# A change to a kernel

A Trainium2 kernel in Tile. Each change is traced through the code before it is run; then its result is given, and at the end why.

## The inputs

From the reference program:

~~~python
D_MODEL = 1024
BATCH = 1
SEQ = 128
DEPTH = 2
DEC_BATCH = 1
DEC_SEQ = 1024
PAST_LEN = 128
GRID_W = 64
N_MIXERS = 2
N_HYENA = (DEPTH + 1) // 2
N_ATTN = DEPTH // 2
N_HEADS = 8
HEAD_DIM = D_MODEL // (2 * N_HEADS)
V_DIM = 2 * HEAD_DIM
ROPE_THETA = 10000.0
ROT_FREQS = HEAD_DIM // 4
Q_BLOCK = 128
HYENA_ORDER = 2
SHORT_W = 3
EMB_BANDS = 16
EMB_DIM = 1 + 2 * EMB_BANDS
FILTER_HIDDEN = 64
DECAY_TARGET = 1e-2
DECAY_PCT_SHORT = 0.3
DECAY_PCT_LONG = 1.5
D_FF = 2816
EPS = 1e-6
kernel_name = "hyena_diffattn_prefix_dit_step"
_drawn_inputs = setup_inputs
def setup_inputs(seed: int = 0) -> dict:
    key = jax.random.key(seed)
    ks = iter(jax.random.split(key, 40))
    D = D_MODEL
    def nrm(shape, s):
        return jax.random.normal(next(ks), shape, jnp.float32) * s
    return {
        "x_prompt": nrm((BATCH, SEQ, D), 1.0),
        "x_sample": nrm((DEC_BATCH, DEC_SEQ, D), 1.0),
        "cache_k": nrm((DEC_BATCH, N_ATTN, N_HEADS, PAST_LEN, V_DIM), 1.0),
        "cache_v": nrm((DEC_BATCH, N_ATTN, N_HEADS, PAST_LEN, V_DIM), 1.0),
        "c": nrm((DEC_BATCH, D), 1.0),
        "c_ctx": nrm((D,), 1.0),
        "w_ada": nrm((DEPTH, D, 6 * D), 0.5 * D ** -0.5),
        "b_ada": nrm((DEPTH, 6 * D), 0.01),
        "norm_w": 1.0 + nrm((DEPTH, 4, D), 0.05),
        "hy_w_in": nrm((N_HYENA, D, 3 * D), D ** -0.5),
        "hy_b_in": nrm((N_HYENA, 3 * D), 0.01),
        "hy_w_short": nrm((N_HYENA, SHORT_W, 3 * D), SHORT_W ** -0.5),
        "hy_b_short": nrm((N_HYENA, 3 * D), 0.01),
        "hy_f_w1": nrm((N_HYENA, EMB_DIM, FILTER_HIDDEN), EMB_DIM ** -0.5),
        "hy_f_b1": nrm((N_HYENA, FILTER_HIDDEN), 0.1),
        "hy_f_freq": 1.0 + nrm((N_HYENA, FILTER_HIDDEN), 0.05),
        "hy_f_w2": nrm((N_HYENA, FILTER_HIDDEN, FILTER_HIDDEN), FILTER_HIDDEN ** -0.5),
        "hy_f_b2": nrm((N_HYENA, FILTER_HIDDEN), 0.1),
        "hy_f_w3": nrm((N_HYENA, FILTER_HIDDEN, 2 * D), FILTER_HIDDEN ** -0.5),
        "hy_d_bias": nrm((N_HYENA, D), 0.5),
        "hy_w_out": nrm((N_HYENA, D, D), D ** -0.5),
        "hy_b_out": nrm((N_HYENA, D), 0.01),
        "at_w_qkv": nrm((N_ATTN, D, 3 * D), D ** -0.5),
        "at_w_out": nrm((N_ATTN, D, D), D ** -0.5),
        "at_lambda_q1": nrm((N_ATTN, HEAD_DIM), 0.1),
        "at_lambda_k1": nrm((N_ATTN, HEAD_DIM), 0.1),
        "at_lambda_q2": nrm((N_ATTN, HEAD_DIM), 0.1),
        "at_lambda_k2": nrm((N_ATTN, HEAD_DIM), 0.1),
        "at_subln": 1.0 + nrm((N_ATTN, V_DIM), 0.05),
        "ffn_w_up": nrm((DEPTH, D, 2 * D_FF), D ** -0.5),
        "ffn_w_dw": nrm((DEPTH, 3, 2 * D_FF), 3 ** -0.5),
        "ffn_b_dw": nrm((DEPTH, 2 * D_FF), 0.01),
        "ffn_w_down": nrm((DEPTH, D_FF, D), D_FF ** -0.5),
    }
def setup_inputs(seed=0):
    import zlib
    import numpy as np
    out = dict(_drawn_inputs(seed))
    spreads = {}
    factors = {'cache_k': 2.743,
     'hy_b_in': 8.0,
     'hy_b_short': 7.797,
     'hy_f_freq': 3.536,
     'hy_b_out': 62.226,
     'at_lambda_q1': 8.0,
     'at_lambda_k1': 8.0,
     'at_subln': 17.127,
     'ffn_b_dw': 8.0}
    for name, (base, spread) in spreads.items():
        noise = np.random.default_rng([zlib.crc32(name.encode()), seed]).standard_normal(out[name].shape)
        drawn = base * np.exp(spread * noise) if base else spread * noise
        out[name] = __import__('jax').numpy.asarray(drawn.astype(out[name].dtype))
    for name, factor in factors.items():
        out[name] = (out[name] * factor).astype(out[name].dtype)
    return out
~~~

## The kernel

This version passes the check below. Parts that the changes do not touch are left out, as marked.

~~~python
import math
from contextlib import ExitStack
import numpy as np
import concourse.bass as bass
import concourse.tile as tile
from concourse import mybir
from concourse._compat import with_exitstack
F32 = mybir.dt.float32
F32R = mybir.dt.float32r
AF = mybir.ActivationFunctionType
ALU = mybir.AluOpType
AX = mybir.AxisListType
P = 128
D = 1024
KT = 8
NT = 9
# ... lines 17 to 22 left out
UOFF = (0, 385, 769)
HOFF = ((1, 130, 258), (1, 129, 257), (1, 129, 257))
HALO = {2: (1, 127, 0), 3: (0, 0, 386), 5: (2, 127, 0), 6: (1, 0, 385)}
def run(gen):
    for _ in gen:
        pass
@with_exitstack
def tile_step(ctx: ExitStack, tc: tile.TileContext, a: dict, stages=("hy", "ffn0", "attn", "ffn1")):
    nc = tc.nc
    pe, act, dve, pool, sync = nc.tensor, nc.scalar, nc.vector, nc.gpsimd, nc.sync
    cst = ctx.enter_context(tc.tile_pool(name="cst", bufs=1))
    sb = ctx.enter_context(tc.tile_pool(name="sb", bufs=1))
    psp = ctx.enter_context(tc.tile_pool(name="psp", bufs=1, space=bass.MemoryType.PSUM))
    banks = psp.tile([P, 8, 512], F32, name="banks")
    cnt = [0]
    def nm(s):
        cnt[0] += 1
        return f"{s}{cnt[0]}"
    def bt(shape, name="b", dtype=F32):
        return sb.tile([P] + list(shape), dtype, tag="b", bufs=23, name=nm(name))
    def st(shape, name="s", dtype=F32):
        return sb.tile([P] + list(shape), dtype, tag="s", bufs=10, name=nm(name))
    def ht(name="h"):
        return sb.tile([P, KT, 388], F32R, tag="h", bufs=6, name=nm(name))
    def sm(name="sm"):
        return sb.tile([P, 1], F32, tag="sm", bufs=24, name=nm(name))
    def et(shape, name="e", dtype=F32):
        return sb.tile([P] + list(shape), dtype, tag="e", bufs=4, name=nm(name))
    order = list(range(8))
    where = {}
    def ps(name="ps", pin=False):
        b = order.pop(0)
# ... lines 55 to 57 left out
        else:
            order.append(b)
        return t
    def unpin(t):
        order.append(where.pop(id(t))[0])
    def f(ap):
        return ap.bitcast(F32)
# ... lines 65 to 68 left out
    x_d = [tc.dram_tile((P, D), F32, name=f"x_d{t}") for t in range(NT)]
    m_d = [[tc.dram_tile((4, D), F32, name=f"m_d{l}_{q}") for q in range(6)] for l in range(2)]
# ... lines 71 to 85 left out
    class Pipe:
        def __init__(self, items):
            self.todo, self.live = iter(items), []
        def step(self, start=1):
            for g in list(self.live):
                if next(g, self) is self:
                    self.live.remove(g)
            for _ in range(start):
                g = next(self.todo, None)
                if g is not None:
                    next(g)
                    self.live.append(g)
# ... lines 98 to 107 left out
    def ada_cols(l, qs, lead, late, mk=bt):
        pt = ps("adac", True)
        v = pt[:, 0:2 * len(qs) * KT].rearrange("p (n c) -> p n c", c=2)
        raw, turn, n_ = [], [], 8 * len(qs)
        for n in range(n_ + lead):
            if n < n_:
                raw.append(mk([4, 256], "adac"))
                sync.dma_start(raw[-1], a["w_ada"][l, 4 * qs[0] + n // 2, :, 4 * (n % 2):4 * (n % 2) + 4, :])
            if n >= lead:
                i, h = divmod(n - lead, 2)
                w = raw.pop(0)
# ... lines 119 to 124 left out
                if n - lead & 3 == 3:
# ... lines 126 to 128 left out
                    turn.append((n, i // 2, r))
                while turn and (n >= turn[0][0] + late or n == n_ + lead - 1):
                    _, j, r = turn.pop(0)
# ... lines 132 to 135 left out
    def new_ab():
        return sb.tile([P, 2, 2, KT], F32, tag="ab", bufs=2, name=nm("ab"))
# ... lines 138 to 151 left out
    def ada_item(l, n, h, box, lead, ab):
        raw = bt([4, 256], "adar")
        sync.dma_start(raw, a["w_ada"][l, n, :, 4 * h:4 * h + 4, :])
# ... lines 155 to 157 left out
        for _ in range(lead):
            yield
        ws = halves(raw, bt, [4, 256], True)
        del raw
# ... lines 162 to 165 left out
        for k in range(4):
            for i, w in enumerate(ws):
# ... lines 168 to 174 left out
        dve.tensor_tensor(out=m4, in0=pt[0:4, 0:256], in1=box.pop("b4"), op=ALU.add)
        unpin(box.pop("pt"))
# ... lines 177 to 194 left out
    def ada_rows(l, qs, mcol):
        cb = [bt([D], "cb") for _ in range(2)]
# ... lines 197 to 211 left out
        for n, (q, k) in enumerate(todo):
# ... lines 213 to 224 left out
    def ab_from(l, which, mcol):
        ab = sb.tile([P, 2, 2, KT], F32, tag="ab", bufs=2, name=nm("ab"))
# ... lines 227 to 240 left out
    def g_steps(l, which, halves=False):
        wp = bt([D], "wp")
        sync.dma_start(wp, a["norm_w"][l, 2 * which + 1:2 * which + 2, :].partition_broadcast(P))
        gs, g2 = [bt([D], "G") for _ in range(2)], []
        src = m_d[l][3 * which + 2]
        for c in range(2):
            sync.dma_start(gs[c], src[c:c + 1, :].partition_broadcast(P))
            if halves:
                g2.append(bt([D], "g2"))
                sync.dma_start(g2[c], src[c + 2:c + 3, :].partition_broadcast(P))
        for g in gs:
            yield
            if halves:
                dve.tensor_tensor(out=g, in0=g, in1=g2.pop(0), op=ALU.add)
            dve.scalar_tensor_tensor(out=g, in0=g, scalar=32.0, in1=wp, op0=ALU.mult, op1=ALU.mult)
        yield gs
    def make_g(*args):
        *_, gs = g_steps(*args)
        return gs
    def inv_norm(ss, more):
        v = sm("v")
        if more is None:
            pool.tensor_scalar(v, ss, D * EPS, None, ALU.add)
        else:
            pool.tensor_scalar(v, ss, more, D * EPS, ALU.add, ALU.add)
        r = sm("r")
        pool.tensor_tensor(out=r, in0=v, in1=mhalf, op=ALU.pow)
        return r
    def new_h():
        return {}
    def get_h(hs, c):
        if c not in hs:
            hi, lo = ht("hi"), ht("lo")
            hs[c] = (hi, lo)
            for t in (hi, lo):
                if c == 0:
# ... lines 277 to 280 left out
        return hs[c]
# ... lines 282 to 288 left out
    def prenorm(T, x, ab, hs, halo=True):
# ... lines 290 to 306 left out
        hi, lo = get_h(hs, c)
# ... lines 308 to 310 left out
        if halo and T in HALO:
            c2, j, col = HALO[T]
            for s, d in zip((hi, lo), get_h(hs, c2)):
                dve.tensor_copy(d[:, :, col:col + 1], f(s[:, :, o + j:o + j + 1]))
        yield
    def load_x(T, src=None):
        x = et([D], "x")
        sync.dma_start(x, x_d[T] if src is None else src)
        return x
    def postnorm(T, x, acc, gs, out=None):
# ... lines 321 to 326 left out
        for h in range(2):
            dve.scalar_tensor_tensor(out=junk[:, 512 * h:512 * h + 512], in0=acc[h], scalar=r,
                                     in1=gs[kind][:, 512 * h:512 * h + 512], op0=ALU.mult, op1=ALU.mult)
        yield
        dst, n = x_d[T] if out is None else out, 2 if T == NT - 1 else 1
        for h in range(n):
            r = slice(D // n * h, D // n * (h + 1))
# ... lines 334 to 336 left out
    def advance(queue, n=1):
        if n < 0:
            while queue:
                run(queue.pop(0))
        i = 0
        while i < min(n, len(queue)):
            if next(queue[i], queue) is queue:
                queue.pop(i)
            else:
                i += 1
    class Ahead:
        def __init__(self, *parts):
            self.parts = list(parts)
        def step(self, upto=None):
            while self.parts and (upto is None or upto > 0):
                self.parts.pop(0)()
                upto = None if upto is None else upto - 1
# ... lines 354 to 356 left out
    def ffn(l, hs, gs, nxt, queue, extra=iter(()), late=(), after=None):
        steps = [(c, s) for c in range(3) for s in range(NJ)]
        NG = len(steps)
        raw, spl, hid, accs = {}, {}, {}, {}
        def load(g, parts=range(3)):
            if g < NG:
                s = steps[g][1]
                for i in parts:
                    raw[g, i] = bt([KT, P], "wr")
                    sync.dma_start(raw[g, i], a["ffn_up"][l, s, :, i] if i < 2 else a["ffn_down"][l, s])
        def split_w(g, i):
            if g < NG:
                spl[g, i] = halves(raw.pop((g, i)), bt, [KT, P])
        def up(g, i):
# ... lines 371 to 373 left out
            wh, wl = spl.pop((g, i))
            hh, hl = hs[c]
# ... lines 376 to 399 left out
        def down(*gs):
            c, s0 = steps[gs[0]]
            if s0 == 0:
                accs[c] = [[ps("acc", True) for _ in range(2)] for _ in range(3)]
            parts = []
            for g in gs:
                hh, hl = hid.pop(g)
                wh, wl = (w.rearrange("p k m -> p (k m)") for w in spl.pop((g, 2)))
                parts += [(hh, wh), (hh, wl), (hl, wh)]
            seq = [(i, n, h) for i in range(3) for n in range(len(parts)) for h in range(2)]
            if len(gs) > 1:
                seq.sort(key=lambda x: (2, x[2], x[1]) if x[0] == 2 else (x[1] // (len(parts) - 3), x[0]))
            for i, n, h in seq:
                o = OFFS[c][i]
                s_, w_ = parts[n]
                pe.matmul(accs[c][i][h], s_[:, o:o + P], w_[:, 512 * h:512 * h + 512],
                          start=s0 == 0 and n == 0, stop=steps[gs[-1]][1] == NJ - 1 and n == len(parts) - 1)
        def tail(c):
            posts, xs = [], [load_x(3 * c + i) for i in range(3)]
            for i, x in enumerate(xs):
                T = 3 * c + i
                gen = postnorm(T, x, accs[c][i], gs, to_out(T) if nxt is None else None)
                next(gen)
                if c == 2 and nxt is None:
                    run(gen)
                for t in accs[c][i]:
                    unpin(t)
                posts.append(gen)
            accs.pop(c)
            if c < 2:
                queue.extend(posts)
                if late != ():
                    late.extend(nxt(3 * c + i, None) for i in range(3))
                elif nxt is not None:
                    queue.extend(nxt(3 * c + i, x) for i, x in enumerate(xs))
                return
            pres = [] if nxt is None else [nxt(3 * c + i, x) for i, x in enumerate(xs)]
            for g in posts:
                run(g)
            if after:
                after.step()
            for g in pres:
                next(g)
# ... lines 443 to 497 left out
    def fwd8(A, B, out):
# ... lines 499 to 503 left out
        AB = cplx("fAB")
# ... lines 505 to 514 left out
        Pp, Q = AB[:, 0], AB[:, 1]
# ... lines 516 to 549 left out
    def hyena():
        hs = {}
# ... lines 552 to 564 left out
        def consts():
            sync.dma_start(hvec, a["hy_vec"])
            yield
            dve.memset(z2, 0.0)
            dve.tensor_scalar(nbin, hvec[:, :, 0], -1.0, None, MUL)
            t = st([24], "hvt")
            tt(t, hvec[:, :, 1], hvec[:, :, 2], ADD)
            tt(t, t, hvec[:, :, 3], ADD)
            tt(t, t, hvec[:, :, 0], MUL)
            tt(hvec[:, :, 4], hvec[:, :, 4], t, ADD)
# ... lines 575 to 704 left out
        class Conv:
# ... lines 706 to 713 left out
            def turn(self, room):
                self.u = bt([8, P], "uT")
                for g in range(2):
                    pt = ps("ut")
                    for i in range(4):
                        pe.transpose(pt[:, i * P:(i + 1) * P], self.v[:, 4 * g + i, :], ident)
                    act.activation(self.u[:, 4 * g:4 * g + 4, :], pt.rearrange("p (r n) -> p r n", r=4), AF.Copy)
                pt = ps("utp") if room is None else room
                pe.transpose(pt[:, P:2 * P], self.vp, ident)
                self.uq = st([P], "uTp")
                act.activation(self.uq, pt[:, P:2 * P], AF.Copy)
                self.v = self.vp = None
# ... lines 726 to 785 left out
            def gate(self):
# ... lines 787 to 793 left out
                pool.dma_start(yx_d[1:NT, :, self.j, :].rearrange("t p n -> p t n"),
# ... lines 795 to 814 left out
        raw, spl = {}, {}
        def load_w(i):
            if i < NW:
                j, i3 = divmod(i, 3)
                raw[i] = bt([KT, P], "wr")
                sync.dma_start(raw[i], a["hy_in"][PARTS[i3] * KT + j])
        def split_w(i):
            if i < NW:
                spl[i] = halves(raw.pop(i), bt, [KT, P], i > 2)
        def group(i, c):
            n = NCOL[c]
            wh, wl = spl[i]
            hh, hl = hs[c]
# ... lines 828 to 848 left out
        def main(filt, pipe, starts, between, tail):
            prev = conv = old = None
            for j in range(KT):
                last = j == KT - 1
                d, new, done, nf = {}, None, [0] * 3, None
                for s in range(9):
# ... lines 855 to 859 left out
                    done[i3] += 1
                    if done[i3] == 3:
                        spl.pop(i)
                    if prev is not None:
# ... lines 864 to 870 left out
                    elif c == 1:
                        split_w(i + 1)
                    elif c == 2:
                        load_w(i + 2)
                    pipe.step(starts(j, s))
                    if s == (7 if j == 0 else 6):
                        new = Conv(j, filt, {0: d[2], 1: d[0], 2: d[1]})
# ... lines 878 to 880 left out
                    if s == (6 if last else 7):
                        if conv and last:
                            conv.back()
                        new.turn(None)
                        if conv and not last:
                            conv.back()
                    elif s == (7 if last else 8):
                        new.base()
# ... lines 889 to 901 left out
                    elif s < 4 and conv:
                        conv.mul(s - 2)
                    elif s < 6 and conv:
                        conv.gather(s - 4)
                    if last:
                        if s in (6, 7):
                            filt.spread(s - 6)
                        if s == 8:
                            conv.gate()
                            between(j, 9)
                            new.spread()
# ... lines 913 to 921 left out
                old, conv, filt = conv, new, nf
            short(*prev)
            del prev, pt, d, old, new
            hs.clear()
            return tail(conv, pipe, mats)
        return hs, consts, load_mats, filter_mlp, Filter, load_w, split_w, main, yx_d
    LAM_INIT = 0.8 - 0.6 * math.exp(-0.3)
    NKS = D + P
    def attention(hs):
# ... lines 931 to 934 left out
        qd = [tc.dram_tile((2, P, D), F32, name=f"qd{j}") for j in range(KT)]
        kd = [tc.dram_tile((2, P, D), F32, name=f"kd{j}") for j in range(KT)]
        kcd = [tc.dram_tile((2, P, P), F32, name=f"kcd{j}") for j in range(KT)]
# ... lines 938 to 943 left out
        def consts():
            lt = bt([4, 64], "lt")
            sync.dma_start(lt, a["at_lam"].partition_broadcast(P).rearrange("p o (i d) -> p (o i) d", i=4))
            sync.dma_start(subl, a["at_subln"].rearrange("o d -> d o"))
            yield
            tt(lt[:, 0:4:2], lt[:, 0:4:2], lt[:, 1:4:2], MUL)
            r2 = sb.tile([P, 2], F32, tag="r2", bufs=1, name=nm("r2"))
            dve.tensor_reduce(out=r2, in_=lt[:, 0:4:2], axis=AX.X, op=ADD)
            yield
            act.activation(r2, r2, AF.Exp)
            yield
            tt(lamc, r2[:, 1:2], r2[:, 0:1], SUB)
            dve.tensor_scalar(lamc, lamc, -LAM_INIT, None, ADD)
            dve.tensor_scalar(subl, subl, (1.0 - LAM_INIT) * math.sqrt(P), None, MUL)
            dve.memset(epsc, P * EPS)
        ORDER = [(p, j) for j in range(KT - 2) for p in (0, 1, 2)]
        ORDER = ORDER[:-1] + [(p, j) for j in (KT - 2, KT - 1) for p in (0, 1)] + [(2, j) for j in range(KT - 3, KT)]
        raw, spl, prompt = {}, {}, {}
        class Context:
            def __init__(self, j, q):
                self.j, self.q = j, q
            def weights(self, k):
                pt = [ps("cs")[:, 0:P] for _ in range(2)]
                for m in range(2):
                    r = slice(64 * m, 64 * m + 64)
                    pe.matmul(pt[m], self.q[r], k[r], start=True, stop=True)
                del self.q
                self.t = bt([7, P], "ctx")
                mx, l, e = [sm("mx") for _ in range(2)], [sm("l") for _ in range(2)], [self.t[:, m] for m in range(2)]
# ... lines 973 to 977 left out
            def turn(self):
                pt = ps("ct")
                pe.transpose(pt[:, 0:P], self.t[:, 0], ident)
                act.activation(self.t[:, 2], pt[:, 0:P], AF.Copy)
            def rest(self):
                o = self.t[:, 4]
                pt = ps("co")
                pe.matmul(pt[:, 0:P], self.t[:, 2], self.t[:, 3], start=True, stop=True)
                act.activation(o, pt[:, 0:P], AF.Copy)
                r = norm_rows(o, self.el, self.t[:, 5])
                yield
                yield
                act.activation(o, o, AF.Copy, scale=r)
                yield
                pt = ps("coT")
                pe.transpose(pt[:, 0:P], o, ident)
                act.activation(self.t[:, 6], pt[:, 0:P], AF.Copy, scale=subl)
                pool.dma_start(ot_d[0][0][:, self.j], self.t[:, 6])
                del prompt[self.j], self.t
# ... lines 997 to 1010 left out
        def load_w(i):
            if i < len(ORDER):
                p, j = ORDER[i]
                raw[i] = bt([KT, P], "wr")
                sync.dma_start(raw[i], a["at_qkv"][p * KT + j])
        def split_w(i):
            if i < len(ORDER):
                spl[i] = halves(raw.pop(i), bt, [KT, P])
        def finish(i, d):
            p, j = ORDER[i]
            xs, xp = d
            if p < 2:
# ... lines 1023 to 1029 left out
                if p == 0:
                    prompt[j] = Context(j, xp)
                yield
                if p == 1:
                    prompt[j].weights(xp)
# ... lines 1035 to 1040 left out
                    act.activation(ck, pt[:, P:2 * P], AF.Copy)
                    split(ckh, ckl, ck)
                    pool.dma_start(a["new_k"][j], kt)
                    pool.dma_start(kcd[j][0], f(ckh))
                    pool.dma_start(kcd[j][1], f(ckl))
                yield
                yield
                if p == 1:
                    prompt[j].turn()
                tt(xs, xs, rope[0], MUL)
                tt(rot, rot, rope[1], MUL)
                tt(xs, xs, rot, ADD)
                yield
                hi, lo = et([D], "qh", F32R), et([D], "ql", F32R)
                split(hi, lo, xs)
                dst = (qd, kd)[p][j]
                pool.dma_start(dst[0], f(hi))
                pool.dma_start(dst[1], f(lo))
            else:
                context = prompt[j]
                yield
                v, vp = bt([8, P], "v"), context.t[:, 3]
                for g in range(2):
                    pt = ps("vt")
                    for q in range(4):
                        o = (4 * g + q) * P
                        pe.transpose(pt[:, q * P:(q + 1) * P], xs[:, o:o + P], ident)
                    act.activation(v[:, 4 * g:4 * g + 4], pt.rearrange("p (q n) -> p q n", q=4), AF.Copy)
                pt = ps("vpt")
                pe.transpose(pt[:, 0:P], xp, ident)
                act.activation(vp, pt[:, 0:P], AF.Copy)
                pool.dma_start(a["new_v"][j], vp)
                pool.dma_start(vd[j], v)
                del v, vp, xs, xp, d
                yield
                yield
                yield from context.rest()
        def project(queue):
            last = len(ORDER)
            runs = [range(3)] + [range(i, i + 1) for i in range(3, last - 3)] + [range(last - 3, last)]
            seq = [(i, c) for r in runs for c in range(3) for i in r]
            ahead.step()
            load_w(3)
            const = consts()
            pend, out, done = [], {}, [0] * last
            for n, (i, c) in enumerate(seq):
                p, j = ORDER[i]
                wh, wl = spl[i]
                if c == 2:
                    advance(queue, -1)
                if i not in out:
                    out[i] = bt([D], "xs"), st([P], "xp")
                xs, xp = out[i]
                hh, hl = hs[c]
# ... lines 1095 to 1111 left out
                elif i < last - 3:
# ... lines 1113 to 1117 left out
                        load_w(i + 2 + c)
                advance(queue, 2 if n else 0)
                if n == 3:
                    load_rope()
                if n > 3:
                    next(const, None)
                pend = [q for q in pend if next(q, q) is not q]
                done[i] += 1
                if done[i] == 3:
                    spl.pop(i)
                    pend.append(finish(i, out.pop(i)))
                    next(pend[-1])
                del wh, wl, xs, xp, hh, hl
                if n >= len(seq) - 6 and n % 3 == 2:
                    hs.pop((n - len(seq) + 6) // 3)
                    if n == len(seq) - 1 - 3:
                        load_head(0)
            hs.clear()
            next(pend[-1])
            late.extend(pend)
        ahead = Ahead(lambda: (load_w(0), load_w(1)), lambda: (split_w(0), split_w(1), load_w(2)), lambda: split_w(2))
        heads, late = {}, []
        def load_head(j):
            if j >= KT:
                return
            Q, Kh, Kl = (sb.tile([P, 2, 1552], F32R, tag="h", bufs=6, name=nm("hd")) for _ in range(3))
            for m in range(2):
                r = slice(64 * m, 64 * m + 64)
                for h in range(2):
                    o = slice(64 * h, 64 * h + 64)
                    sync.dma_start(f(Q[o, m, 0:D]), qd[j][h][r])
                    for i, t in enumerate((Kh, Kl)):
                        sync.dma_start(f(t[o, m, 0:D]), kd[j][i][r])
                        sync.dma_start(f(t[o, m, D:D + P]), kcd[j][i][r])
            V, Vx = bt([8, P], "V"), st([P], "Vx")
            sync.dma_start(V, vd[j])
            sync.dma_start(Vx, a["cache_v"][j])
            heads[j] = (Q, Kh, Kl, V, Vx)
        def vtile(j, i):
            return heads[j][3][:, i] if i < 8 else heads[j][4]
        sbank = [banks[:, 0:3, :], banks[:, 3:6, :]]
        NK, SP = NT, 384
        class Unit:
            def __init__(self, j, t):
                self.j, self.t = j, t
                self.e, self.l, self.mx, self.ct = [None] * 2, [None] * 2, [None] * 2, []
            def score(self, m, bs):
                Q, Kh, Kl = heads[self.j][0:3]
                q0 = P * (self.t - 1)
                for b in bs:
                    for i, K in enumerate((Kh, Kl)):
                        pe.matmul(sbank[m][:, b, 0:SP], Q[:, m, q0:q0 + P], K[:, m, b * SP:b * SP + SP],
# ... lines 1170 to 1182 left out
            def turn(self, g):
                for i in range(3):
                    o = (3 * g + i) * P
                    pe.transpose(ctb[:, i * P:(i + 1) * P], self.c[:, o:o + P], ident)
            def evac(self, g):
                t = st([3, P], "cT")
                act.activation(t, ctb[:, 0:3 * P].rearrange("p (i n) -> p i n", i=3), AF.Copy)
                self.ct.append(t)
# ... lines 1191 to 1200 left out
        ctb, pob = banks[:, 6, :], banks[:, 7, :]
        def flush(us, o):
            for i in range(4):
# ... lines 1204 to 1210 stand in the diff
            n = len(units)
            obuf = [bt([8, P], "obuf") for _ in range(2)]
            for i, u in enumerate(units):
                u.o = obuf[i // 8 % 2][:, i % 8, :]
            done = []
            def at(i):
# ... lines 1217 to 1222 stand in the diff
                    v.turn(0)
                if w:
                    w.copy()
                if v:
# ... lines 1227 to 1232 stand in the diff
                    p.exp(1)
                if v:
                    v.evac(1)
# ... lines 1236 to 1239 left out
                if w:
                    w.square()
                if v:
# ... lines 1243 to 1253 stand in the diff
                    u.largest(1)
                    u.exp(0)
                if len(done) == 4:
                    flush(done, obuf[(i - 4) // 8 % 2][:, (i - 4) // 4 % 2 * 4:(i - 4) // 4 % 2 * 4 + 4])
                    done = []
                if w:
                    w.scale()
                if v:
                    v.value(2)
                    if v.t == NT - 1:
                        heads.pop(v.j)
                if w:
# ... lines 1266 to 1272 stand in the diff
        return Stage(ahead, project), attend, lambda T: ot_d[(T + 3) // 4][(T - 1) % 4 if T else 0]
    def row_bias(src):
        b1, b2, bo = et([D], "bo1"), et([D], "bo2", F32R), et([D], "bo", F32R)
# ... lines 1276 to 1284 left out
    class OutProj:
        def __init__(self, wname, fetch, nk, bsrc, src):
            self.wname, self.fetch, self.nk, self.bsrc, self.src = wname, fetch, nk, bsrc, src
            self.bias = self.rest = None
            self.dma = bsrc is not None
            self.raw, self.w, self.y, self.acc = {}, {}, {}, {}
        def slots(self):
            return [sb.tile([P, 3104], F32R, tag="h", bufs=6, name=nm("wo")) for _ in range(2)]
        def load_w(self, k, pair=None):
            if pair is None:
                self.raw[k] = bt([D], "wor")
            else:
                self.raw[k] = f(pair[k % 2][:, D * (k // 2 - 1):D * (k // 2)])
            sync.dma_start(self.raw[k], a[self.wname][k])
        def split_w(self, k, h=None):
# ... lines 1300 to 1303 left out
            r = slice(0, D) if h is None else slice(512 * h, 512 * h + 512)
            split(*(t[:, r] for t in self.w[k]), self.raw[k][:, r], self.dma)
            if h != 0:
                del self.raw[k]
        def load_y(self, T, part=None):
            if T < NT:
                ks = slice(self.nk - 1 if part else 0, self.nk - 1 if part == 0 else self.nk)
                if not part:
                    self.raw["y", T] = bt([KT, P], "yt")
                sync.dma_start(self.raw["y", T][:, ks], self.fetch(T)[:, ks])
        def split_y(self, T, part=None):
            if T < NT:
                ks = slice(self.nk - 1 if part else 0, self.nk - 1 if part == 0 else self.nk)
                if not part:
                    if part == 0:
                        if T == 0:
                            self.yroom = self.slots()
                        self.y[T] = [t[:, D * T:D * T + P * self.nk].rearrange("p (k n) -> p k n", n=P)
                                     for t in self.yroom]
                    else:
                        self.y[T] = [bt([self.nk, P], "y", F32R) for _ in range(2)]
                split(*(t[:, ks] for t in self.y[T]), self.raw["y", T][:, ks], T > 0 and part is not None)
                if part != 0:
                    del self.raw["y", T]
        def load_bias(self):
            if self.bsrc is not None:
                self.bias = row_bias(self.bsrc)
        def mm(self, T, ks):
            if T not in self.acc:
                self.acc[T] = [ps("yo", True) for _ in range(2)]
            acc = self.acc[T]
            for k in ks:
                hi, lo = (t[:, k] for t in self.y[T]) if k < self.nk else (t[T] for t in self.rest)
                wh, wl = self.w[k]
                end = k == KT - 1
                for n, (s_, w_) in enumerate(((hi, wh), (hi, wl), (lo, wh))):
                    for h in range(2):
                        pe.matmul(acc[h], s_, w_[:, 512 * h:512 * h + 512], start=k == 0 and n == 0,
                                  stop=end and self.bias is None and n == 2)
                if end:
                    if self.bias is not None:
                        for h in range(2):
                            pe.matmul(acc[h], self.bias[0], self.bias[1][:, 512 * h:512 * h + 512],
                                      start=False, stop=True)
                    self.y.pop(T)
                if T == NT - 1:
                    self.w.pop(k)
# ... lines 1351 to 1357 stand in the diff
                    if T == NT - 1:
                        after.step(1)
                    self.mm(T, range(k, 3))
                    if T + 2 not in self.y and ("y", T + 2) not in self.raw:
                        self.load_y(T + 2)
                    x = load_x(T, None if self.src is None else self.src[T])
                if ready is not None:
                    run(ready)
                if T < NT:
                    self.mm(T, range(max(k, 3), KT))
                if T == 2:
                    self.yroom = None
                if T == NT - 1:
                    after.step()
                if T + 1 < NT and T + 1 not in self.y and ("y", T + 1) in self.raw:
                    self.split_y(T + 1)
                if post is not None:
                    Tp, xp = post
                    acc = self.acc.pop(Tp)
                    run(postnorm(Tp, xp, acc, gs))
# ... lines 1378 to 1384 stand in the diff
    def to_out(T):
        return a["y_prompt"] if T == 0 else a["y_sample"][(T - 1) * P:T * P]
    def test(T, x):
        sync.dma_start(a["y"][T], x)
        yield
    def prelude():
        hs, consts, load_mats, filter_mlp, Filter, load_w, split_w, main, yx_d = hyena()
        filt = Filter(0)
        cols = ada_cols(0, (0, 1), 6, 3)
        mlp = filter_mlp()
        xs, xn = {}, {}
        for n in range(16 + 6):
            adac, v = next(cols)
            if n == 0:
                next(mlp)
            if n in (6, 8, 13, 14, 16):
                next(mlp, None)
            if n == 3:
                hi, lo = get_h(hs, 0)
                hi1, lo1 = get_h(hs, 1)
            if n == 4:
                ab = ab_cols(0, 0, new_ab(), 0, v)
                next(ab)
# ... lines 1408 to 1410 left out
            if n in (13, 15, 17, 18):
                T = (13, 15, 17, 18).index(n)
                xn[T] = center(xs.pop(T))
# ... lines 1414 to 1416 left out
            if n == 16:
                const = consts()
                next(const)
# ... lines 1420 to 1428 left out
        p0 = [ps("tr") for _ in range(2)]
        for k in range(KT):
            pe.transpose(p0[k // 4][:, k % 4 * P:k % 4 * P + P], xn[0][:, k * P:k * P + P], ident)
        p1 = [ps("tr") for _ in range(4)]
# ... lines 1433 to 1436 left out
        ab = next(ab)
        unpin(adac)
        h0, h1, h3 = bt([KT, P], "hh"), [bt([4, 2 * P], "hh") for _ in range(2)], bt([KT, P], "hh")
# ... lines 1440 to 1444 left out
        p3 = [ps("tr") for _ in range(2)]
# ... lines 1446 to 1450 left out
        def place(hi, lo, ks, o, n, h):
            dve.tensor_copy(hi[:, ks, o:o + n], h)
            dve.tensor_tensor(out=lo[:, ks, o:o + n], in0=h, in1=f(hi[:, ks, o:o + n]), op=ALU.subtract)
        for g in range(2):
            ks = slice(4 * g, 4 * g + 4)
            place(hi, lo, ks, o, P, h0[:, ks])
            place(hi, lo, ks, o2, 2 * P, h1[g])
            place(hi, lo, ks, HALO[3][2], 1, h3[:, ks, 0:1])
# ... lines 1459 to 1461 left out
        next(const, None)
        place(hi1, lo1, slice(0, KT), HOFF[1][0], P, h3)
        filt.mlp(0)
        pre = {}
        for T in range(4, NT):
            pre[T] = prenorm(T, xs.pop(T) if T in xs else load_x(T, a["x9"][T]), ab, hs)
        for T in (4, 5):
            next(pre[T])
        del xn, h0, h1, h3, hi, lo, hi1, lo1, p0, p1, p3, v, adac
        def between(j, s):
            if j == 0 and s < 4:
                if s < 3:
                    next(pre[s + 6])
                for T in ((4,), (5, 6), (7,), (8,))[s]:
                    run(pre[T])
                if s == 0:
                    split_w(2)
            if j == KT - 1:
# ... lines 1480 to 1484 left out
                if s == 7:
                    hs.pop(0)
# ... lines 1487 to 1490 left out
                    op.load_y(0, 0)
                if s == 9:
                    hs.pop(1)
# ... lines 1494 to 1496 left out
                    op.load_y(1, 0)
                    op.split_y(0, 0)
# ... lines 1499 to 1503 left out
        def tail(conv, pipe, mats):
# ... lines 1505 to 1510 left out
            op.load_y(2, 0)
            op.mm(0, range(3))
            op.split_y(1, 0)
            conv.mul(0)
            op.split_w(5)
            op.mm(0, (3, 4))
            op.split_y(2, 0)
            op.load_y(0, 1)
            op.load_y(1, 1)
            op.load_y(2, 1)
            conv.mul(1)
            op.split_w(6)
            op.mm(1, range(5))
            op.split_w(7)
            op.split_y(0, 1)
            op.split_y(1, 1)
            op.split_y(2, 1)
            conv.gather(0)
            op.mm(0, (5,))
            pair.clear()
            op.mm(1, (5,))
            op.mm(0, (6,))
            op.mm(2, range(4))
# ... lines 1534 to 1538 left out
            mats.clear()
            op.load_y(3)
            op.mm(1, (6,))
            conv.finish()
            op.mm(2, range(4, 7))
            ys, yp = halves(conv.yx[0], bt, [D]), halves(conv.yx[1], st, [P])
            op.split_y(3)
# ... lines 1546 to 1549 left out
    mcol = [sb.tile([P, 6, KT, 2], F32, tag=f"mcol{l}", bufs=1, name=nm("mcol")) for l in range(2)]
    ab_a, g_f = [], []
    def extra0():
# ... lines 1553 to 1557 left out
        next(g)
# ... lines 1559 to 1563 left out
        ab_a.append(ab_from(1, 0, mcol[1]))
# ... lines 1565 to 1569 left out
    def extra1():
        for _ in range(6):
# ... lines 1572 to 1577 left out
        next(g)
        for _ in range(3):
# ... lines 1580 to 1582 left out
    def later(T, x):
        if x is None:
            x = load_x(T)
            yield
        yield from prenorm(T, x, ab_a[0], hs1, False)
    queue, late, hs, hs1, hs2 = [], [], {}, {}, {}
    with tc.manual_schedule():
        setup()
        ada_setup()
        op, gs, ab = prelude()
        if "ffn0" not in stages:
            op.go(gs, test, queue, (KT - 1, KT - 1), Ahead())
            return
        project, attend, fetch = attention(hs1)
        f0 = ffn(0, hs, g_f, later, queue, extra0(), late, project)
        f1 = ffn(1, hs2, g_f, None, queue, extra1())
        op.go(gs, lambda T, x: prenorm(T, x, ab, hs), queue, (KT - 1, KT - 1, KT - 1), f0.ahead)
        f0.main()
        project.main(queue)
        op = OutProj("at_out", fetch, KT, None, None)
        gs, box = [], []
        U = KT * (NT - 1)
        def hook(i):
# ... lines 1606 to 1610 left out
            if n == 9:
                box.append(g_steps(1, 0))
            if n in (9, 15, 16):
# ... lines 1614 to 1626 stand in the diff
        advance(queue, -1)
def layout(inp):
    g = {k: np.asarray(v) for k, v in inp.items()}
# ... lines 1630 to 1676 left out
    for i, n in enumerate(("hy_f_freq", "hy_f_b1", "hy_f_b2")):
# ... lines 1678 to 1703 left out
def kernel(**inputs):
# ... lines 1705 to 1712 left out
    with tile.TileContext(nc) as tc:
        tile_step(tc, aps)
# ... lines 1715 to 1717 left out
~~~

## The check

Each version is built for the chip and then run in the instruction-level simulator with its race detector on. The run must end, and the outputs must be finite and agree with the reference within bounds. A version can fail by a data race, a semaphore race, a deadlock, NaN or inf, wrong values, a read of memory that it has not written, or a refusal by the build. The simulator fills memory that was never written with NaN and refuses most reads of bytes that still belong to an earlier tile. Tile gives a tile its slot at its first write; tiles of one tag take their slots in the order in which the code first writes them, while other ready work may be reordered; a deadlock over slots is found when the kernel is built. The race detector takes semaphore waits and drains, with what follows from them, as order. Queue order serves between TensorE's matmuls and transposes, except in the row-tile case below; on another engine it does not order a compute instruction's write after an earlier compute instruction's read, whatever the distance. It also counts as data races, when nothing orders them, two engines on one PSUM bank and 32-partition quadrant, reads included; two matmuls from different row tiles of one tiling mode into one bank and quadrant; and two Pool instructions in which different Q7 cores both read or both write the same 16 partitions, the cores being counted from each operand's start partition. A wait on an engine's compute instruction covers its earlier compute instructions. Most reads of SBUF or PSUM bytes last written under another tensor's name are refused, padding included.

## Change 1, to the kernel above

~~~diff
--- before.py
+++ after.py
@@ -1204,7 +1204,7 @@
                 pe.transpose(ctb[:, i * P:(i + 1) * P], o[:, i], ident)
             act.activation(o, ctb.rearrange("p (i n) -> p i n", i=4), AF.Copy, scale=subl)
             sync.dma_start(ot_d[1 + us[0].t // 4][:, :, us[0].j].rearrange("t p n -> p t n"), o)
-        def attend(hook):
+        def attend(hook, fill):
             order.clear()
             order.append(6)
             units = [Unit(j, t) for j in range(KT) for t in range(1, NT)]
@@ -1217,6 +1217,8 @@
                 return units[i] if 0 <= i < n else None
             for i in range(n + 3):
                 u, p, v, w = at(i), at(i - 1), at(i - 2), at(i - 3)
+                if i == n:
+                    order[:] = range(3)
                 if u and u.t == 1:
                     load_head(u.j + 1)
                 if v:
@@ -1227,6 +1229,8 @@
                     v.evac(0)
                 if u:
                     u.score(0, (0, 1, 2))
+                elif v:
+                    fill()
                 if v:
                     v.turn(1)
                 if p:
@@ -1243,11 +1247,15 @@
                     v.value(0)
                 if u:
                     u.score(1, (0,))
+                if u is None and v:
+                    fill()
                 if v:
                     v.turn(2)
                     v.value(1)
                 if u:
                     u.score(1, (1, 2))
+                elif v:
+                    fill()
                 if v:
                     v.evac(2)
                 if u:
@@ -1266,7 +1274,7 @@
                     done.append(w)
                 late[:] = [q for q in late if next(q, q) is not q]
                 if i == n + 2:
-                    order[:] = range(6)
+                    order.extend((3, 4, 5))
                 hook(i)
             flush(done, obuf[1][:, 4:8])
             order.extend((6, 7))
@@ -1351,7 +1359,7 @@
         def go(self, gs, nxt, queue, done, after):
             pre, post = {}, None
             for T in range(NT + 1):
-                lag = 3 if len(done) > 2 else 2
+                lag = 3
                 ready = pre.pop(T - lag, None) if T < 4 + lag else None
                 if T < NT:
                     k = done[T] if T < len(done) else 0
@@ -1378,7 +1386,8 @@
                     for t in acc:
                         unpin(t)
                     pre[Tp] = nxt(Tp, xp)
-                    next(pre[Tp])
+                    if Tp < NT - 1:
+                        next(pre[Tp])
                 post = (T, x)
             self.room = self.rest = None
             queue.extend(pre[T] for T in sorted(pre))
@@ -1614,13 +1623,14 @@
                 gs[:] = next(box[0]) or ()
             if 18 <= n < 24:
                 op.split_w(5 + (n - 18) // 2, n % 2)
-            if n in (22, 23):
-                op.load_y(n - 22)
-            if n in (25, 26):
-                op.split_y(n - 25)
+            if n in (15, 22):
+                op.load_y(n // 22)
+            if n in (17, 25):
+                op.split_y(n // 25)
             if n == 26:
-                op.mm(0, range(KT))
-        attend(hook)
+                op.mm(0, ks)
+        ks = [*range(KT)]
+        attend(hook, lambda: op.mm(0, (ks.pop(0),)))
         ab = ab_from(1, 1, mcol[1])
         op.go(gs, lambda T, x: prenorm(T, x, ab, hs2), queue, (KT,), f1.ahead)
         f1.main()
~~~

### Trace

1. The hunks in order.
- `attend(hook, fill)`: a new parameter.
- At `i == n`, `order[:] = range(3)`: PSUM banks 0 to 2 go to `ps()`.
- Three `fill()` calls, for when `u` is None and `v` exists: matmuls of `op.mm(0, ...)` into two pinned banks, reading `op.y[0]` and `op.w[k]`.
- At `i == n + 2`, `order.extend((3, 4, 5))` replaces `order[:] = range(6)`.
- `go`: `lag = 3` always.
- `go`: `next(pre[Tp])` is skipped for Tp = 8.
- `hook`: `load_y(0)` at n = 15, `load_y(1)` at 22, `split_y(0)` at 17, `split_y(1)` at 25, and `op.mm(0, ks)` at 26. Tag "b" slots and the DRAM tiles `ot_d` are touched.
- `ks` is a list of eight indices, and the lambda pops one per call.

2. Trips of `attend`. `units` has 8 * 8 = 64 entries, so `i` runs 0 to 66. At i = 64, u = None, p = unit 63, v = unit 62, w = unit 61, giving three fills (k = 0, 1, 2). At i = 65, v = unit 63 gives three more (k = 3, 4, 5). At i = 66, v = `at(64)` = None, so there are no fills. `ks` is then [6, 7], which `op.mm(0, ks)` consumes. All eight k are covered once and in order. k = 0 has `start` and k = 7 has `stop`. `ks` is bound before `attend` is called. The fill count closes.

3. Are the banks free at i = 64? `sbank[0]` is banks 0 to 2. The last `score(0, ...)` is for unit 63 at i = 63, and `u.exp(0)` follows in the same trip. At i = 64 `p.exp(1)` reads `sbank[1]`, banks 3 to 5. The first fill takes `ps("yo", True)` twice, banks 0 and 1, leaving order [2]. Tile tracks accesses to `banks` and makes the matmul wait for the exp reads. The two halves sit in separate banks, so the bank-wide clearing of written bits by a first matmul, as the Trainium skill's PSUM page describes, does not touch the other group. Banks 3 to 5 are added at i = 66, after `exp(1)` of unit 63 at i = 64, and 6 and 7 follow the last flush. No bank appears twice. Closed.

4. The relation of `n` in `hook` to `i`. The line defining it is left out. The version before the change fixes it: `op.mm(0, range(KT))` ran at n == 26 and needs two pinned banks. `order` held the single bank 6 until `order[:] = range(6)` at i == 66, where a second `order.pop(0)` would otherwise find an empty list. The last `i` is 66, so n = 26 is i = 66. With one step of n per trip, as `split_w(5 + (n - 18) // 2, n % 2)` uses it, n = i - 40. Thus n = 15 is i = 55, 17 is 57, 22 is 62, 23 is 63 and 25 is 65.

5. Tile 0. `load_y(15 // 22)` = `load_y(0)` at i = 55 reads `ot_d[0][0]`. Its columns are written by `pool.dma_start(ot_d[0][0][:, self.j], self.t[:, 6])` in `Context.rest`. The last such generators are in `late`, stepped once per trip from i = 0, and have only a handful of yields, so they finish long before 55. `split_y(17 // 25)` = `split_y(0)` at i = 57 precedes the first fill at 64. The weights: `split_w` 5, 6, 7 end at n = 23, i = 63, also before the fills. Closed.

6. Tile 1. `load_y(22 // 22)` = `load_y(1)` now runs in `hook(62)`; before it ran at n = 23, `hook(63)`. `fetch(1)` is `ot_d[(1 + 3) // 4][0]` = `ot_d[1][0]`. With `part` None and nk = 8, `ks = slice(0, 8)`, so all eight head columns are read. Who writes column 7? `flush` does, with `ot_d[1 + us[0].t // 4][:, :, us[0].j]`. For head 7 and t = 1 to 4 the units are 56 to 59, and `us[0].t // 4` = 0, hence `ot_d[1][:, :, 7]`.

7. When does that flush run? Unit q is `w` at i = q + 3, and `done.append(w)` comes late in the trip. Unit 59 is appended at i = 62, after that trip's test `if len(done) == 4`. A first-trips check: units 0 to 3 are appended at i = 3 to 6 and flushed at i = 7 from `obuf[(7 - 4) // 8 % 2]` = obuf[0], rows 0 to 3, matching `u.o`. For the group in question the flush is at i = 63: (63 - 4) // 8 % 2 = 1 and (59 // 4) % 2 = 0, so obuf[1] rows 0 to 3, matching units 56 to 59.

8. So in `hook(62)` four units lie in `done` but their DMA to `ot_d[1][:, :, 7]` has not been issued. It comes one trip later. Could Tile order the load behind it? The trace is in program order under `manual_schedule`, where the load precedes the store. Tile can only make the later store wait on the earlier load. The load therefore takes column 7 of `ot_d[1][0]` when nothing has written it. No other printed write reaches that column; `ot_d[0]` is a different tile. The old placement, `hook(63)`, follows the flush in the same trip, which confirms that the earlier timing sat exactly on the limit.

9. The consequence. Unwritten memory holds NaN in the simulator. The DMA reads it into `raw["y", 1]`, `split_y(1)` at i = 65 processes it, and k = 7 of tile 1 would spread it to every column of 128 rows. The read comes first.

10. `go`. With done = (8,), `lag` = 3 lets `pre.pop(T - 3)` run for T = 3 to 6. The rest go to `queue`, where `sorted(pre)` preserves their order. For Tp = 8 the generator enters the queue unstarted, and `advance` starts it with `next`. At T = 0, k = 8, so `range(8, 3)` and `range(8, 8)` are empty and `acc[0]` already exists. Closed on the printed lines.

11. Slots of tag "b". Tile 0's raw and split tiles are held about seven trips longer (23 slots in all). The hook's other holders are left out, so the total cannot be formed. It stays a smaller risk.

12. Weighing. The early `load_y(1)` is certain on every schedule: column 7 of `ot_d[1][0]` is read at i = 62 and first stored at i = 63. The possible slot shortage is unproven. Bank handling and fills close. The forecast is a read of memory never written, with NaN as the way it would otherwise surface.

Verdict before the run: it reads memory that it has not written, or goes out of bounds (chance of passing: 6 in 100).

### Result

The version produced NaN or inf.

~~~text
NonfiniteError: ot_d4_5450 has 16384 nan elements, 12.5%
~~~

## Trying a fix

Steps 6 to 8 found this fault. The 16384 nan elements are 128 * 128, and 12.5% is one head column of eight: column 7, which `load_y(1)` reads from `ot_d[1][0]` one trip before its flush. The name `ot_d4_5450` likely belongs to that four-tile tensor.

~~~diff
--- before.py
+++ after.py
@@ -1624,6 +1624,6 @@
             if 18 <= n < 24:
                 op.split_w(5 + (n - 18) // 2, n % 2)
-            if n in (15, 22):
-                op.load_y(n // 22)
+            if n in (15, 23):
+                op.load_y(n // 23)
             if n in (17, 25):
                 op.split_y(n // 25)
~~~

At n = 23, `hook(63)` follows the flush of units 56 to 59 in the same trip, so the load waits for a store already issued. 15 // 23 is 0 and 23 // 23 is 1, so both tiles are still loaded, and `split_y(1)` at n = 25 comes later. The raw tile takes its tag "b" slot one trip later, which adds no pressure. Tile 0's longer-held slots and the late start of `pre[8]` stay unproven and could hide a second fault. Chance of passing: 83 in 100.

The patched version passed the check.

The patched version passed, so the slot doubt in the forecast hid no second fault that the check finds; it was not run on a chip. The patch cures the fault: the load now follows its store in the code. It gives up the one-trip earlier load of tile 1. Tile 0's early load, the `fill()` calls and `lag = 3` stay. None of these was tested alone. The tensor's name and n = i - 40 rest on left-out lines.

## Why change 1 failed

A DRAM load traced before the only store to its bytes takes what was there, since Tile can only make the later store wait for the load. That order comes from the code; the NaN fill is the check's. Before the change, `load_y(1)` at n = 23 stood after `flush` in the same trip, so Tile made it wait. A chip would be harmed too (not run): the load would take whatever DRAM held.

The trace in hindsight. The forecast named the right cause: steps 6 to 8 decided it. The run reported it as NaN, which step 12 named only as "the way it would otherwise surface".

Step 11 is wrong for the raw tile in "Tile 0's raw and split tiles are held about seven trips longer". The raw tile was held from n = 22 to 25, three trips, and is now held from n = 15 to 17, two trips. The split tiles start at n = 17 instead of 25, eight trips earlier.

Step 4 infers n = i - 40 because the line is left out; the one missing column and the passing 23 agree with it. The slot doubt of step 11 is settled: the failing version was built and ran, and the patched version keeps tile 0's load at 15 and its split at 17.

To carry over. When a hook that loads a DRAM tile is moved to an earlier trip of a pipelined loop, find the trip in which the last column of that tile is stored. Count the batching (here four units, flushed one trip after the fourth is appended), and check that the load stands after that store in program order.
